# A change to a kernel

A Trainium2 kernel in raw Bass. Each change is traced through the code before it is run; then its result is given, and at the end why.

## The inputs

From the reference program:

~~~python
D_MODEL = 2048
BATCH = 1
SEQ = 256
DEPTH = 1
GLA_HEADS = 4
GLA_DK = (D_MODEL // 2) // GLA_HEADS
GLA_DV = D_MODEL // GLA_HEADS
GLA_GATE_RANK = 16
GLA_GATE_NORMALIZER = 16.0
GLA_CHUNK = 64
MLA_HEADS = 16
MLA_Q_RANK = D_MODEL // 4
MLA_KV_RANK = 512
MLA_NOPE = 128
MLA_ROPE = 64
MLA_V = 128
ROPE_THETA = 10000.0
Q_BLOCK = 128
FFN_HIDDEN = ((8 * D_MODEL // 3 + 255) // 256) * 256
NORM_EPS = 1e-6
N_MOD = 6
IN_WIDTHS = (GLA_HEADS * GLA_DK, GLA_HEADS * GLA_DK, GLA_HEADS * GLA_DV, GLA_HEADS * GLA_DV,
             GLA_GATE_RANK, MLA_Q_RANK, MLA_KV_RANK, MLA_ROPE, D_MODEL, D_MODEL)
IN_TOTAL = sum(IN_WIDTHS)
DEPTH_2 = 2
MEM_LEN = 256
HEAD_DIM = 128
MIX_W = D_MODEL
MEM_HEADS = 4
MEM_W = MEM_HEADS * HEAD_DIM
POOL_W = MIX_W - MEM_W
POOL_WINDOWS = (2, 4, 8, 16)
POOL_GROUPS = len(POOL_WINDOWS)
POOL_GC = POOL_W // POOL_GROUPS
NSA_W = MIX_W - MEM_W
NSA_HEADS = NSA_W // HEAD_DIM
NSA_KV_HEADS = 4
NSA_GROUP = NSA_HEADS // NSA_KV_HEADS
CMP_LEN = 32
def setup_inputs(seed=0):
    out = dict(first_inputs(seed))
    for name, value in second_inputs(seed + 1).items():
        if name != "x":
            out[name + "_2"] = value
    return out
def setup_inputs(seed=0):
    import zlib
    import numpy as np
    out = dict(_drawn_inputs(seed))
    spreads = {}
    factors = {'norm_mix_g': 8.0,
     'gla_onorm_g': 8.0,
     'mla_q_norm_g': 8.0,
     'mla_kv_norm_g': 8.0,
     'norm_ffn_g': 8.0,
     'mem_norm_g_2': 8.0,
     'a_pool_scale_2': 2.737,
     'kv_norm_g_2': 8.0,
     'cmp_pe_2': 4.339}
    for name, (base, spread) in spreads.items():
        noise = np.random.default_rng([zlib.crc32(name.encode()), seed]).standard_normal(out[name].shape)
        drawn = base * np.exp(spread * noise) if base else spread * noise
        out[name] = __import__('jax').numpy.asarray(drawn.astype(out[name].dtype))
    for name, factor in factors.items():
        out[name] = (out[name] * factor).astype(out[name].dtype)
    return out
~~~

## The kernel

This version passes the check below. Parts that the changes do not touch are left out, as marked.

~~~python
import math
from contextlib import ExitStack
import numpy as np
import concourse.bass as bass
from concourse import mybir
F32 = mybir.dt.float32
F32R = mybir.dt.float32r
I32 = mybir.dt.int32
ALU = mybir.AluOpType
ACT = mybir.ActivationFunctionType
AX = mybir.AxisListType
P = 128
S = 256
TT = S // P
D = 2048
DC = D // P
NT = 512
BLK = NT // P
EPS = 1e-6
GLA_H, GLA_DK, GLA_DV, RANK = 4, 256, 512, 16
LEVELS = 7
MLA_H, NOPE, ROPE, QR, KVR = 16, 128, 64, 512, 512
HALF_H = MLA_H // 2
FFN = 5632
FFN_PARTS = (6, 5)
MEM_H, HD = 4, 128
POOL_W, POOL_G, POOL_GC = 1536, 4, 384
NSA_H, NSA_G = 12, 4
CMP_LEN, CMP_STRIDE, CMP_HID = 32, 16, 256
NCMP = (S - CMP_LEN) // CMP_STRIDE + 1
# ... lines 31 to 52 left out
VECTORS = {}
# ... lines 54 to 65 left out
        at, w = CONST[name]
# ... lines 67 to 94 left out
class Product:
    def __init__(self, name, tiles, kp, kc=4, width=NT, split=True, mode="T", dmas=1, rider=0, late=False, across=False, flat=False):
        self.name, self.tiles, self.kp, self.kc, self.width = name, tiles, kp, kc, width
        self.split, self.mode, self.dmas, self.rider = split, mode, dmas, rider
        self.slots = kp + (kp // rider if rider else 0)
        for b in (2, 4):
            if (b * kp) % 4 == 0 and tiles % b == 0:
                break
        self.body, self.turns = (b, tiles // b) if tiles % b == 0 and (b * kp) % 4 == 0 else (tiles, 1)
        if late or flat:
            self.body, self.turns = tiles, 1
        self.order = [(tb, q) for tb in range(self.body) for q in range(kp)]
        if late:
            first = [(tb, q) for tb in range(2) for q in range(kp - 1)] + [(0, kp - 1), (1, kp - 1)]
            self.order = first + self.order[2 * kp:]
        if across:
            self.order = [(tb, q) for q in range(kp) for tb in range(tiles)]
# ... lines 112 to 117 stand in the diff
    return 1024 // STRIPS[s][1]
AHEAD_OF_ALL = [(0, 0)]
AFTER = {"mem_k0": [[(0, 1)], [(0, 2)], [(0, 3)], [(0, 4)]],
         "mem_v0": [[(0, 5)], [(0, 6)], [(0, 7)], [(1, 0), (1, 1)]],
# ... lines 122 to 137 left out
for _h, _n in enumerate(FFN_PARTS):
    PRODUCTS += [Product(f"ffn_in{_h}", 2 * _n, 4, mode="N", flat=True, rider=0 if _h else 4), Product(f"ffn_down{_h}", 4, _n, mode="N")]
PRODUCTS += [Product("pool_u", 3, 4), Product("pool_zu", 3, 4), Product("pool_qm", 1, 4), Product("pool_zm", 1, 4),
# ... lines 141 to 149 stand in the diff
             Product("nsa_zq", 3, 4), Product("nsa_qm", 1, 4), Product("nsa_zm", 1, 4),
             Product("nsa_out", 4, 4, mode="N", late=True)]
LAST_BY_HALVES = {"w_out": 1, "nsa_out": 2}
# ... lines 153 to 156 left out
G = {}
# ... lines 158 to 160 left out
USED = []
# ... lines 162 to 164 left out
def into_ring(kind, dmas, freed=1):
# ... lines 166 to 174 left out
_p = _s = _t = _d = 0
_a = STRIP_TILES
for _at in AHEAD_OF_ALL:
    strip_into_ring(*_at)
# ... lines 179 to 185 stand in the diff
        into_ring("ada" if _ada else "split" if _g.split else "plain", 1 if _ada else _g.dmas)
        for _at in AFTER[_g.name][_k] if _g.name in AFTER else ():
            strip_into_ring(*_at)
# ... lines 189 to 201 stand in the diff
    _g.precut = len(CUT_IN_NORM[_g.name][1]) if _g.name in CUT_IN_NORM else CUT_EARLY.get(_g.name, int(_g.first_ahead))
    G[_g.name] = _g
ADA_TILES = _a
class Norm:
    def __init__(self, name, n, split=True, sums="pairs", turns=False, tmp=False):
        self.name, self.n, self.split, self.sums, self.turns, self.tmp = name, n, split, sums, turns, tmp
# ... lines 208 to 212 left out
N = {}
_a = _c = _k = _m = _pl = _tm = _tu = _di = 0
for _g in NORMS:
    _g.k, _g.a0, _g.m0, _g.c0, _g.plain0, _g.tmp0, _g.turn0, _g.diag0 = _k, _a, _m, _c, _pl, _tm, _tu, _di
# ... lines 217 to 224 left out
    N[_g.name] = _g
# ... lines 226 to 234 left out
for _g in PRODUCTS:
    if _g.name in STEPS:
# ... lines 237 to 239 left out
class Steps:
    def __init__(self, eng, sem):
        self.eng, self.sem, self.n = eng, sem, 0
    def wait(self, ins):
        self.n += 1
        ins.then_inc(self.sem, 1)
        self.eng.wait_ge(self.sem, self.n)
def program(nc, A, out):
    with ExitStack() as ctx:
        def sem(name):
            return ctx.enter_context(nc.semaphore(name))
        base = (nc.sbuf_base + 63) // 64 * 64
        arena = ctx.enter_context(nc.sbuf_tensor("arena", [P, (nc.sbuf_usable_end - base - 64) // 4], F32))
        KB = 1024
        RAW, WHI, WLO, XB, HB, OB, BIG, SMALL = (k * KB for k in (0, 32, 48, 64, 80, 112, 144, 192))
        def at(name, off, shape, dt=F32):
            return nc.alloc_sbuf_tensor_at(name, shape, dt, offset=base + off)
# ... lines 257 to 262 stand in the diff
        o_hi = at("o_hi", OB, [P, DC, S], F32R)
        o_lo = at("o_lo", OB + 16 * KB, [P, DC, S], F32R)
        mem_rows = at("mem_rows", OB + 16 * KB, [P, TT, D])
# ... lines 266 to 330 left out
        kc = at("kc", BIG, [P, NSA_G, S])
        vc = at("vc", BIG + 4 * KB, [P, NSA_G, S])
        ks = at("ks", BIG + 8 * KB, [P, NSA_G, S])
        vs = at("vs", BIG + 12 * KB, [P, TT, NT])
        kw = at("kw", BIG + 16 * KB, [P, NSA_G, S])
# ... lines 336 to 346 stand in the diff
        small = [SMALL]
        def keep(name, shape, dt=F32):
            off = small[0]
# ... lines 350 to 377 left out
        tile_ps = [ctx.enter_context(nc.psum_tensor(f"tile_ps{i}", [P, 1024], F32)) for i in range(2)]
        misc_ps = [ctx.enter_context(nc.psum_tensor(f"misc_ps{i}", [P, 1024], F32)) for i in range(2)]
        bank = [misc_ps[i // 2][:, (i % 2) * 512:(i % 2 + 1) * 512] for i in range(4)]
# ... lines 381 to 384 left out
        def vec(name, i=0, n=1):
            a, _ = VECTORS[name]
            return cols[:, a + i:a + i + n]
        ident, ones = cst("ident"), cst("ones")
# ... lines 389 to 391 left out
        SCRATCH, SOURCE, DEST, GAIN = {}, {}, {}, {}
# ... lines 393 to 414 left out
        landed = [sem(f"landed{i}") for i in range(4)]
        cut_hi = sem("cut_hi")
        cut_lo = sem("cut_lo")
        piece_done = sem("piece_done")
# ... lines 419 to 453 left out
        gl_red, gl_o, gl_out = sem("gl_red"), sem("gl_o"), sem("gl_out")
        la_hi, la_lo, gla_rounded = sem("la_hi"), sem("la_lo"), sem("gla_rounded")
        ld_x_again = sem("ld_x_again")
# ... lines 457 to 463 stand in the diff
            return w.rearrange("(c p) n -> p c n", p=P)
        w_in = rows(A["w_in"][0])
        ada_w, w_out = rows(A["ada_w"][0]), rows(A["w_out"][0])
# ... lines 467 to 476 left out
        def ffn_cols(part):
            first = sum(FFN_PARTS[:part]) * NT
# ... lines 479 to 488 left out
        SRC = {"mem_k0": plain(mem_kv[0], 0), "mem_v0": plain(mem_kv[0], NT),
# ... lines 490 to 506 left out
        for n_, name in enumerate(("nsa_kc", "nsa_vc", "nsa_ks", "nsa_vs", "nsa_kw", "nsa_vw")):
# ... lines 508 to 516 left out
        def turns(eng, g, peel=False):
# ... lines 518 to 523 left out
        def do_next(steps):
            for do in steps:
                if do:
                    do()
                return
# ... lines 529 to 533 left out
        def in_groups(steps, sizes):
            at_ = [sum(sizes[:k]) for k in range(len(sizes))]
# ... lines 536 to 558 left out
        def placed(at_):
            return [at_.get(k) for k in range(max(at_) + 1)]
# ... lines 561 to 573 left out
        def tile_is_done(eng, g, i, tb):
            eng.wait_ge(piece_done, g.p0 + g.done_at[tb] + per(i, g.body * g.kp))
# ... lines 576 to 591 left out
        def strip_sums(s, n):
            base_ = bank[(3, 2, 3)[s]]
            part, b = n // (STRIPS[s][1] // P), n % (STRIPS[s][1] // P)
            at_ = part * DC + STRIPS[s][0] // P + b
            return base_[:, at_:at_ + 1]
        def psum_tile(g, tb):
            return tile_ps[(g.t0 + tb) % 2], taken[(g.t0 + tb) % 2]
        def pair_unit(h, tt, nk, scores, v, apart=1, **rest):
# ... lines 600 to 621 left out
        def nsa_units():
# ... lines 623 to 625 left out
            for h in range(0, NSA_H, 2):
                for tt in range(TT):
# ... lines 628 to 630 left out
                    at_ = slice(tt * NCMP, (tt + 1) * NCMP)
# ... lines 632 to 635 left out
                    for b, (k, v) in enumerate(((ks, vs), (kw, vw))):
                        units.append(pair_unit(
                            h, tt, nk, lambda h: [(nsa_q[:, h, q], k[:, group(h), 0:nk])],
                            lambda h: [v[:, j, gv(h)] for j in range(tt + 1)],
                            add=cst("causal")[:, 2 * P - nk:2 * P], gate=gate(1 + b), first=False, last=b == 1, **rest))
# ... lines 641 to 652 left out
        def _(sp):
            x_in, mem_in = A["x"][0], A["mem_2"][0]
            sp.dma_start(c_row[:], A["c"].rearrange("a (r p) -> (a r) p", p=P)).then_inc(ld_c, 16)
            sp.dma_start(const[:], A["const"]).then_inc(ld_const, 16)
            for tt in range(TT):
                sp.dma_start(mem_rows[:, tt], mem_in[tt * P:(tt + 1) * P]).then_inc(ld_mem[tt], 16)
            def free_slot(g, i, r):
# ... lines 660 to 667 stand in the diff
                    elif now:
                        sp.wait_ge(s_, BEFORE[kind][r - 3])
            def load_ada(g, i, tb, q):
                a, e, r = ada_place(g, tb, q)
                col = bass.ds(per(i, g.ada_tiles(g.body) * NT) + a * NT, NT)
                sp.dma_start(w_raw[r % 4][:].rearrange("p (c n) -> p c n", c=4),
                             ada_w[:, 4 * e:4 * e + 4, col]).then_inc(landed[r % 4], 16)
            def load_strip(s, n):
                r, (c0, w), nc_ = STRIP_RING[s, n], STRIPS[s], strip_chunks(s)
                if r >= 4:
                    free_slot(G["mem_k0"], 0, r)
                dst = w_raw[r % 4][:].rearrange("p (c a n) -> p c a n", c=nc_, a=2)
# ... lines 680 to 685 stand in the diff
                    for e, (tb, q) in enumerate(g.order):
                        free_slot(g, i, ring(g, tb, q))
                        slot = ring(g, tb, q) % 4
                        src = SRC[name](i, tb, g, q)
                        dst = w_raw[slot][:, 0:g.kc * g.width].rearrange("p (c n) -> p c n", c=g.kc)
                        parts = [(dst, src)]
                        if len(src.shape) == 4:
                            dst = dst.rearrange("p c (h e) -> p c h e", h=src.shape[2])
                            parts = [(dst[:, c], src[:, c]) for c in range(g.kc)]
                        elif name == "mla_kr":
                            parts = [(dst[:, :, k * ROPE:(k + 1) * ROPE], src) for k in range(2)]
                        assert len(parts) == g.dmas
                        for d_, s_ in parts:
                            sp.dma_start(d_, s_).then_inc(landed[slot], 16)
# ... lines 700 to 702 left out
                        if name in AFTER:
                            for s, n in AFTER[name][e]:
                                load_strip(s, n)
                            if name == "mem_k0" and e == 3:
                                sp.dma_start(x[:], x_in.rearrange("(t p) d -> p t d", p=P)).then_inc(ld_x, 16)
# ... lines 708 to 713 left out
            sp.wait_ge(piece_done, G["mem_v1"].p1)
            sp.dma_start(gk_w[0:RANK, :], A["gla_gk_w"][0]).then_inc(ld_gk, 16)
            sp.dma_start(gk_w[RANK:RANK + 1, :], A["gla_gk_b"]).then_inc(ld_gk, 16)
            load("gla_k")
            sp.dma_start(gla_const[:].rearrange("p a b c -> p (a b c)"), A["gla_const"]).then_inc(ld_gla, 16)
# ... lines 719 to 721 left out
            for hf in range(2):
                for name in ("mla_qn", "mla_qr", "mla_k", "mla_v"):
                    load(f"{name}{hf}")
            for name in ("mla_wo", "w_out", "ffn_in0", "ffn_down0", "ffn_in1", "ffn_down1",
# ... lines 726 to 733 stand in the diff
                tt, half = k // 2, k % 2
                sp.wait_ge(out_ready[half], tt + 1)
                cs = slice(half * (D // 2), (half + 1) * (D // 2))
                sp.dma_start(out[0, tt * P:(tt + 1) * P, cs], out_rows[:, tt, cs]).then_inc(st_out, 16)
            sp.wait_ge(st_out, 64)
            sp.wait_ge(st_mkv, 64)
        @block.gpsimd
        def _(pool):
            def mem_kv_load(i, after):
                pool.wait_ge(piece_done, G[after].p1)
# ... lines 744 to 754 left out
            def gate_to_row(i, part, mods):
# ... lines 756 to 759 left out
                if i == 0:
                    pool.wait_ge(piece_done, G["mla_wo"].p1)
# ... lines 762 to 767 left out
            pool.wait_ge(piece_done, G["gla_g"].p1)
# ... lines 769 to 771 left out
            pool.wait_ge(sw_turned, sum(FFN_PARTS))
            final_to_part(0)
            final_to_part(1)
            for tb in (2, 3):
                pool.wait_ge(row_gained, tb - 1)
                final_to_part(tb)
# ... lines 778 to 783 stand in the diff
        @block.tensor
        def _(pe):
            def mm(o, l, r, start, stop):
                return nc.tensor.matmul(o, l, r, start=start, stop=stop, skip_group_check=True)
            def product(name, x_hi, x_lo=None, ready=(), chunk_ready=None, between=(), peel=False):
                g, between = G[name], iter(between)
                for s_, v_ in ready:
                    pe.wait_ge(s_, v_)
                for i in turns(pe, g, peel):
                    for e_, (tb, q) in enumerate(g.order):
                        ps, tk = psum_tile(g, tb)
                        use = (g.t0 + tb) // 2
                        if use and q == 0:
                            pe.wait_ge(tk, use + per(i, g.body // 2))
                        if g.split:
                            s_ = g.s0 + e_
                            pe.wait_ge(cut_lo, s_ + 1 + per(i, g.body * g.kp))
                            slots = [w_hi[s_ % 2], w_lo[s_ % 2]]
                            passes = [(0, x_hi), (1, x_hi), (0, x_lo)]
                        else:
                            r = ring(g, tb, q)
                            pe.wait_ge(landed[r % 4], LANDED[r] + per(i, 16 * g.body * g.slots // 4))
                            slots, passes = [w_raw[r % 4]], [(0, x_hi)] + ([(0, x_lo)] if x_lo else [])
# ... lines 807 to 820 left out
                        for c in range(0 if by_halves else g.kc):
                            k = q * g.kc + c
                            begin, end = k == 0, k == g.kp * g.kc - 1
                            if tb == 0 and chunk_ready and (not peel or isinstance(i, int)):
                                for s_, v_ in chunk_ready(k):
                                    pe.wait_ge(s_, v_)
                            for a, (wi, xx) in enumerate(passes):
                                first, final = begin and a == 0, end and a == len(passes) - 1
                                xk = xx(tb, k)
                                if g.mode == "T":
                                    n = xk.shape[-1]
                                    pad = 1 if n == 1 else S
                                    for b in range((g.width + P - 1) // P):
                                        m = min(P, g.width - b * P)
                                        last = mm(ps[0:m, b * pad:b * pad + n], w[wi][:, c, b * P:b * P + m], xk,
                                                  first and (b * pad) % 512 == 0, final)
                                elif g.mode == "N":
# ... lines 838 to 845 stand in the diff
                                                  xk[:, gg * NCMP:(gg + 1) * NCMP], w[wi][:, c, :],
                                                  first and gg == 0, final)
                        last.then_inc(piece_done, 1)
# ... lines 849 to 854 stand in the diff
                pe.wait_ge(ada_done, 4 * (d + 1) + per(i, 4 * n))
                if d:
                    pe.wait_ge(ada_read, d + per(i, n))
# ... lines 858 to 867 left out
            def of(t, c0=0):
                return lambda tb, k: t[:, c0 + k, :]
# ... lines 870 to 916 left out
            def attention_steps(name, values=None):
                us, u0, f0 = UNITS[name], U0[name], FIN0[name]
                n, fins = len(us), [f0]
                def unit_step(s_):
                    if s_ + 1 < n:
                        e_ = s_ + 1
# ... lines 923 to 1103 left out
            for hf in range(2):
# ... lines 1105 to 1107 left out
                turn = rotations(f"mla_q{hf}", cst("rot_mla"), [mla_qr[:, c, :] for c in range(BLK)], f"mla_qr{hf}")
# ... lines 1109 to 1180 left out
                return [(taken[t % 2], t // 2 + 1)] if k % 3 == 0 else []
            product("pool_out", *o, chunk_ready=pooled_or_mem,
                    between=placed({**{k: do for k, do in enumerate([lambda: (mem_a_ready(), mem_a[0]())] + mem_a[1:])},
# ... lines 1184 to 1202 stand in the diff
            product("cmp_k2", of(hidden), ready=[(hid_ready, 1)])
            product("cmp_v2", of(hidden, 2))
            all_taken(pe, G["nsa_gl"])
# ... lines 1206 to 1213 left out
            in_zq, in_qm, in_zm, rest = nsa_woven(attention_steps("nsa"))
# ... lines 1215 to 1229 left out
        def _(act):
            own = Steps(act, act_step)
# ... lines 1232 to 1249 left out
            def cut(g, i, s_, p, r):
                act.wait_ge(landed[r % 4], LANDED[r] + per(i, 16 * g.body * g.slots // 4))
                if s_ >= 2:
                    act.wait_ge(piece_done, SPLIT_AT[s_ + i * g.body * g.kp - 2] + 1)
                for hf in halves(s_):
                    f(w_hi[s_ % 2][:, hf], w_raw[r % 4][:, hf], ACT.Copy).then_inc(cut_hi, 1)
# ... lines 1256 to 1262 left out
            held = []
            def let_go(cuts=None):
                while held and (cuts is None or held[0][0] <= cuts):
                    held.pop(0)[1]()
            def product(name, take=None, between=(), hold=False, later=()):
                g, between = G[name], iter(between)
                if g.split and not g.precut:
                    cut_first(g, 0)
                for i in range(g.turns):
                    for tb in range(g.body):
                        if g.split:
                            first = g.done_at[tb - 1] + 1 if tb else 1
                            for e in range(first, g.done_at[tb] + 1):
                                done = i == 0 and e < g.precut
                                if not done and not (e == g.body * g.kp and i == g.turns - 1 and not g.ahead):
                                    cut(g, i, g.s0 + e, g.p0 + e, ring_of(g, e))
                                let_go(e - first)
                                do_next(between)
                        let_go()
                        if take:
# ... lines 1283 to 1288 stand in the diff
                ps, tk = psum_tile(g, tb)
                tile_is_done(act, g, i, tb)
                take(i, tb, g, ps, tk)
            def copy_to(dst, func=ACT.Copy, scale=1.0, pre=()):
                def take(i, tb, g, ps, tk):
                    for s_, v_ in pre:
                        if tb == 0:
                            act.wait_ge(s_, v_)
                    d = dst(i, tb, g)
                    n = int(np.prod(d.shape[1:]))
                    src = ps[0:d.shape[0], 0:n]
                    if len(d.shape) == 3:
                        src = src.rearrange("p (a b) -> p a b", a=d.shape[1])
                    elif len(d.shape) == 4:
                        src = src.rearrange("p (a b c) -> p a b c", a=d.shape[1], b=d.shape[2])
                    f(d, src, func, scale=scale).then_inc(tk, 1)
                return take
            def chunks(t):
                return lambda i, tb, g: t[:, bass.ds(per(i, g.body * BLK) + tb * BLK, BLK), :]
# ... lines 1308 to 1332 left out
            def apply(name):
                n = N[name]
                cut_in_norm(name, -1)
                if n.split:
                    hi = DEST[name][0]
# ... lines 1338 to 1533 left out
            def latent_rows(name):
                n, dst = N[name], latent[name]
                def take(i, tb, g, ps, tk):
                    for tt in range(TT):
                        act.wait_ge(nm_sq, n.a0 + tt)
                        f(sq_out[:], ps[:, tt * NT:(tt + 1) * NT], ACT.Square, accum_out=row_var[:, tt:tt + 1]).then_inc(nm_sq, 1)
                    act.wait_ge(nm_var, n.k + 1)
                    f(row_rs[:, 0:TT], row_var[:, 0:TT], ACT.Sqrt).then_inc(nm_std, 1)
                    act.wait_ge(lat_root, 1 + (name == "ckv"))
                    act.wait_ge(piece_done, G["gla_wo"].p1)
                    for tt in range(TT):
                        last = f(dst[:, tt, :], ps[:, tt * NT:(tt + 1) * NT], ACT.Copy, scale=row_rs[:, tt:tt + 1])
                    last.then_inc(tk, 1)
                return take
            def latent_high(name):
                act.wait_ge(lat_turned, 1 + (name == "ckv"))
                hi = DEST[name][0]
# ... lines 1551 to 1566 left out
            def merged_high(tb):
                act.wait_ge(wo_turned, tb + 1)
                f(h_hi[:, BLK * tb:BLK * tb + BLK, :], misc_ps[0][:].rearrange("p (a b) -> p a b", a=BLK),
                  ACT.Copy).then_inc(wo_high, 1)
# ... lines 1571 to 1574 left out
            def silu_gate(part):
                def take(i, tb, g, ps, tk):
                    if tb % 2:
                        return
                    n = pairs_before(part) + tb // 2
                    if n:
                        act.wait_ge(sw_turned, n)
                    f(o_tmp[:, 0, :], ps[:], ACT.Silu).then_inc(tk, 1)
                return take
# ... lines 1584 to 1590 stand in the diff
            def spread_out(k):
                act.wait_ge(rs_spread, k + 1)
                f(rstd[:], bank[2][:, 0:S], ACT.Copy).then_inc(rs_ready, 1)
            def silu_tile(z):
                def later(tb, g):
# ... lines 1596 to 1598 left out
                    f(d, d, ACT.Silu).then_inc(z_gate, 1)
                return later
            def scaled_rows(dst):
                def take(i, tb, g, ps, tk):
                    for tt in range(TT):
                        last = f(dst[:, tt, :], ps[:, tt * NT:(tt + 1) * NT], ACT.Copy, scale=row_rs[:, tt:tt + 1])
                    last.then_inc(tk, 1)
                return take
# ... lines 1607 to 1632 left out
            def z_high(n_):
                act.wait_ge(zp_sum, n_ + 1)
                f(z_hi[n_][:], z_pe[:], ACT.Copy).then_inc(zp_hi, 1)
            product("nsa_ks", between=[None, None, None, lambda: z_high(0)])
            product("nsa_vs", scaled_rows(vs), between=[None, None, None, lambda: z_high(1)])
            def scale_x(tb):
                if tb >= 2:
                    act.wait_ge(row_turned, 2 * BLK + tb - 1)
                for tt in range(TT):
                    last = f(x_scaled[tb % 2][:, tt, :], x[:, tt, tb * NT:(tb + 1) * NT], ACT.Copy, scale=row_rs[:, tt:tt + 1])
                last.then_inc(xs_ready, 1)
            def nsa_high(tb):
# ... lines 1645 to 1660 stand in the diff
            product("cmp_k2", copy_to(lambda i, tb, g: k_cmp[:, :]))
            product("cmp_v2", copy_to(lambda i, tb, g: v_cmp[:, :]))
            in_zq, in_qm, in_zm, rest = nsa_woven(attention_steps("nsa"))
            product("nsa_zq", copy_to(chunks(silu_z), ACT.Silu), between=[None] * 4 + in_zq)
# ... lines 1665 to 1669 left out
        def _(dve):
            v = nc.vector
            own = Steps(dve, dve_step)
            def f32(t):
                return t.bitcast(F32)
            def cut(g, i, s_, p, r):
                for e, hf in enumerate(halves(s_)):
                    dve.wait_ge(cut_hi, 2 * s_ + e + 1 + per(i, 2 * g.body * g.kp))
                    ins = v.tensor_tensor(w_lo[s_ % 2][:, hf], w_raw[r % 4][:, hf], f32(w_hi[s_ % 2][:, hf]), ALU.subtract)
                ins.then_inc(cut_lo, 1)
# ... lines 1680 to 1688 left out
            held = []
            def let_go():
                while held:
                    held.pop(0)()
            def product(name, take=None, between=(), hold=False):
# ... lines 1694 to 1696 left out
                for i in range(g.turns):
                    for tb in range(g.body):
                        if g.split:
                            first = g.done_at[tb - 1] + 1 if tb else 1
                            for e in range(first, g.done_at[tb] + 1):
# ... lines 1702 to 1709 left out
                                if e == first:
                                    let_go()
                                do_next(between)
# ... lines 1713 to 1718 stand in the diff
            def read_ada(d):
                if d < ada_reads[0]:
                    return
# ... lines 1722 to 1724 left out
                v.tensor_reduce(mod[:, BLK * a:BLK * a + BLK], in_chunks(bank[3]), AX.X, ALU.add).then_inc(ada_read, 1)
            def ada_piece(g, i, tb, q):
# ... lines 1727 to 1730 left out
                dve.wait_ge(landed[r % 4], LANDED[r] + per(i, 16 * g.body * g.slots // 4))
# ... lines 1732 to 1735 left out
                for c in range(4):
# ... lines 1737 to 1739 left out
                    else:
# ... lines 1741 to 1744 left out
                        ins = v.scalar_tensor_tensor(acc, w[:, c, :], c_act[:, k:k + 1], acc, ALU.mult, ALU.add)
# ... lines 1746 to 1749 left out
            def strip_piece(s, n):
# ... lines 1751 to 1756 left out
                for c in range(nc_):
# ... lines 1758 to 1760 left out
                    else:
                        dve.wait_ge(strip_step, ops + c)
                        ins = v.scalar_tensor_tensor(acc, w[:, c, :], c_act[:, k:k + 1], acc, ALU.mult, ALU.add)
# ... lines 1764 to 1837 left out
            def apply(name, between=(), before={}):
# ... lines 1839 to 1851 left out
                for c in range(n.n + 1):
                    if c in before:
                        before[c]()
                    if c < n.n:
# ... lines 1856 to 1859 left out
                        if shift is None and n.turns:
                            ins = v.scalar_tensor_tensor(tmp[:, c % 2, :], turned_chunk(name, c), gain[:, c:c + 1], rstd[:],
# ... lines 1862 to 1894 left out
            def turn_key_heads(name, t, j):
                if j == 0:
                    all_taken(dve, G[name])
                turn_heads(t[0:32, 2 * j:2 * j + 2, :])
# ... lines 1899 to 1925 left out
                            z_tile = G["nsa_zq"].t0 + (u["chunk"] + u["apart"]) // BLK
# ... lines 1927 to 2233 left out
            def residual_low(name, tb):
                n = N[name]
                for c in range(BLK):
                    k = BLK * tb + c
                    if c % 2 == 0:
                        dve.wait_ge(nm_hi, n.c0 + k + 2)
                    src = misc_ps[tb % 2 if name == "nsa" else 0]
                    v.scalar_tensor_tensor(h_lo[:, k, :], src[:, c * S:(c + 1) * S], GAIN[name][:, k:k + 1],
                                           f32(h_hi[:, k, :]), ALU.mult, ALU.subtract).then_inc(nm_lo, 1)
            def by_root(dst, norms):
                def take(i, tb, g, ps, tk):
                    tile_is_done(dve, g, i, tb)
                    dve.wait_ge(rs_ready, norms)
                    v.tensor_tensor(dst(tb), in_chunks(ps[:]), rstd[:].unsqueeze(1).broadcast_to([P, BLK, S]),
                                    ALU.mult).then_inc(tk, 1)
                return take
            def four(t):
                return lambda tb: t[:, BLK * tb:BLK * tb + BLK, :]
            def pair_low(part, j):
                dve.wait_ge(sw_high, pairs_before(part) + j + 1)
                at_ = slice(BLK * j, BLK * j + BLK)
# ... lines 2255 to 2277 left out
            def centre(g_):
# ... lines 2279 to 2283 left out
                ins = v.scalar_tensor_tensor(run_b[:, cs, :], s_[:, cs, :], 0.5 ** (g_ + 1), u_t[:, cs, :],
# ... lines 2285 to 2296 left out
            def pool_take(i, tb, g, ps, tk):
# ... lines 2298 to 2302 left out
                for c in range(3):
                    cc = 3 * tb + c
                    ins = v.scalar_tensor_tensor(t[:, c, :], ps[:, c * S:(c + 1) * S], vec("a_pool_scale_2", cc),
# ... lines 2306 to 2315 left out
            def z_sum(n_, a):
                if a == 0:
                    if n_:
                        dve.wait_ge(zp_ready, n_)
                    all_taken(dve, G[("nsa_kc", "nsa_vc")[n_]])
                z = (kc, vc)[n_][:].rearrange("p g (n b) -> p b g n", b=CMP_STRIDE)[:, :, :, a:a + NCMP]
                for gg in range(NSA_G):
                    pe_ = vec("cmp_pe_2", n_ * CMP_LEN + 16 * a, 16).unsqueeze(2).broadcast_to([P, 16, NCMP])
                    ins = v.tensor_tensor(z_pe[:, 16 * a:16 * a + 16, gg * NCMP:(gg + 1) * NCMP], z[:, :, gg, :],
                                          pe_, ALU.add)
                if a:
                    ins.then_inc(zp_sum, 1)
            def z_low(n_):
                dve.wait_ge(zp_hi, n_ + 1)
                v.tensor_tensor(z_lo[n_][:], z_pe[:], f32(z_hi[n_][:]), ALU.subtract).then_inc(zp_ready, 1)
            product("nsa_kc", by_root(four(kc), 2), hold=True,
                    between=placed({0: lambda: residual_low("kv", 3), 2: lambda: row_roots(N["kv"])}))
# ... lines 2333 to 2343 stand in the diff
            product("nsa_gl")
            cut_first(G["nsa_zq"], 0)
            product("cmp_k2")
            product("cmp_v2")
            def gates_out():
                dve.wait_ge(gates_turned, 1)
                v.tensor_copy(gates[:], bank[3][:, 0:TT * 3 * NSA_H].rearrange("p (a b) -> p a b", a=TT)).then_inc(gates_ready, 1)
            in_zq, in_qm, in_zm, rest = nsa_woven(attention_steps("nsa"))
# ... lines 2352 to 2376 left out
~~~

## The check

Each version is built for the chip and then run in the instruction-level simulator with its race detector on. The run must end, and the outputs must be finite and agree with the reference within bounds. A version can fail by a data race, a semaphore race, a deadlock, NaN or inf, wrong values, a read of memory that it has not written, or a refusal by the build. The simulator fills memory that was never written with NaN and refuses most reads of bytes that still belong to an earlier tile.

## Change 1, to the kernel above

~~~diff
--- before.py
+++ after.py
@@ -112,6 +112,21 @@
         self.done_at = [self.order.index((tb, kp - 1)) + 1 for tb in range(self.body)]
     def ada_tiles(self, n):
         return n // self.rider if self.rider else 0
+class Pair:
+    def __init__(self, name, parts, turn):
+        self.name, self.parts, self.turn = name, parts, turn
+        self.split, self.rider, self.turns, self.dmas = True, 0, 1, 1
+        self.tiles = self.body = len(parts)
+        self.kp = self.slots = sum(p.kp for p in parts) // len(parts)
+        n, self.pieces = [0] * len(parts), []
+        for k in turn:
+            self.pieces.append((parts[k], n[k]))
+            n[k] += 1
+            if n[k] == parts[k].kp:
+                parts[k].done_at = [len(self.pieces)]
+        assert n == [p.kp for p in parts]
+    def ada_tiles(self, n):
+        return 0
 STRIPS = ((0, 512), (512, 1024), (1536, 512))
 STRIP_TILES = 8
 def strip_chunks(s):
@@ -141,9 +156,10 @@
              Product("pool_w", 4, 1, kc=3, width=POOL_GC), Product("pool_out", 4, 4, mode="N", late=True),
              Product("nsa_kc", 1, 4), Product("nsa_vc", 1, 4),
              Product("nsa_ks", 1, 4), Product("nsa_vs", 1, 4, mode="N"),
-             Product("nsa_kw", 1, 4), Product("nsa_vw", 1, 4, mode="N"),
-             Product("cmp_k1", 1, 4, kc=8, width=CMP_HID, mode="R"),
-             Product("cmp_v1", 1, 4, kc=8, width=CMP_HID, mode="R"),
+             Pair("kw_and_k1", (Product("nsa_kw", 1, 4), Product("cmp_k1", 1, 4, kc=8, width=CMP_HID, mode="R")),
+                  (0, 1, 0, 1, 0, 1, 1, 0)),
+             Pair("vw_and_v1", (Product("nsa_vw", 1, 4, mode="N"), Product("cmp_v1", 1, 4, kc=8, width=CMP_HID, mode="R")),
+                  (0, 1, 0, 1, 0, 1, 1, 0)),
              Product("nsa_q", 3, 4), Product("nsa_gl", 1, 1, kc=16, width=P),
              Product("cmp_k2", 1, 1, kc=2, width=HD, split=False),
              Product("cmp_v2", 1, 1, kc=2, width=HD, split=False, mode="C"),
@@ -179,7 +195,8 @@
 for _i, _g in enumerate(PRODUCTS):
     _g.r0, _g.p0, _g.s0, _g.t0, _g.a0, _g.d0 = len(LANDED), _p, _s, _t, _a, _d
     _g.at = []
-    for _k in range(_g.tiles * _g.slots):
+    _pair = isinstance(_g, Pair)
+    for _k in range(len(_g.pieces) if _pair else _g.tiles * _g.slots):
         _ada = _g.rider > 0 and _k % (_g.rider + 1) == _g.rider
         if not _ada:
             _g.at.append(len(LANDED))
@@ -189,13 +206,16 @@
     _g.at.append(len(LANDED))
     if _g.split:
         SPLIT_AT += range(_p, _p + _g.tiles * _g.kp)
-        USED += [_g.kc * _g.width] * (_g.tiles * _g.kp)
+        USED += [_q.kc * _q.width for _q, _ in _g.pieces] if _pair else [_g.kc * _g.width] * (_g.tiles * _g.kp)
     _p += _g.tiles * _g.kp
     _s += _g.tiles * _g.kp * _g.split
     _t += _g.tiles
     _a += _g.ada_tiles(_g.tiles)
     _d += _g.ada_tiles(_g.tiles)
     _g.p1, _g.t1 = _p, _t
+    for _k, _q in enumerate(_g.parts if _pair else ()):
+        _q.p0, _q.p1, _q.t0, _q.t1 = _g.p0, _p, _g.t0 + _k, _g.t0 + _k + 1
+        G[_q.name] = _q
     _next = PRODUCTS[_i + 1] if _i + 1 < len(PRODUCTS) else None
     _g.ahead = bool(_g.split and _next and _next.split and (_g.turns == 1 or _next.dmas == 1))
     _g.first_ahead = _i > 0 and PRODUCTS[_i - 1].ahead
@@ -257,6 +277,7 @@
         w_raw = [at(f"w_raw{i}", RAW + 8 * KB * i, [P, 2048]) for i in range(4)]
         w_hi = [at(f"w_hi{i}", WHI + 8 * KB * i, [P, 2048], F32R) for i in range(2)]
         w_lo = [at(f"w_lo{i}", WLO + 8 * KB * i, [P, 2048], F32R) for i in range(2)]
+        w_both = [at(f"w_both{i}", WHI + 8 * KB * i, [P, 2, 4096], F32R) for i in range(2)]
         x = at("x", XB, [P, TT, D])
         h_hi = at("h_hi", HB, [P, DC, S], F32R)
         h_lo = at("h_lo", HB + 16 * KB, [P, DC, S], F32R)
@@ -336,11 +357,10 @@
         vw = at("vw", BIG + 20 * KB, [P, TT, NT])
         nsa_q = at("nsa_q", BIG + 24 * KB, [P, NSA_H, S])
         z_pe = at("z_pe", OB, [P, CMP_LEN, NSA_G * NCMP])
-        z_hi = [at(f"z_hi{i}", BIG + (24, 40)[i] * KB, [P, CMP_LEN, NSA_G * NCMP], F32R) for i in range(2)]
-        z_lo = [at("z_lo0", BIG + 32 * KB, [P, CMP_LEN, NSA_G * NCMP], F32R),
-                at("z_lo1", OB + 16 * KB, [P, CMP_LEN, NSA_G * NCMP], F32R)]
+        z_both = [at("z_both0", BIG + 24 * KB, [P, CMP_LEN, P], F32R), at("z_both1", OB + 16 * KB, [P, CMP_LEN, P], F32R)]
+        z_hi, z_lo = ([t[:, :, 64 * k:64 * k + NSA_G * NCMP] for t in z_both] for k in range(2))
         hidden = at("hidden", OB + 8 * KB, [P, 4, NSA_G * NCMP])
-        hid_rows = at("hid_rows", OB + 24 * KB, [NSA_G * NCMP, 2, CMP_HID])
+        hid_rows = at("hid_rows", BIG + 40 * KB, [P, 2, CMP_HID])
         gate_rows = at("gate_rows", OB + 26 * KB, [3 * NSA_H, S])
         v_cmp = at("v_cmp", OB + 30 * KB, [NCMP, NSA_G * HD])
         out_rows = at("out_rows", BIG + 16 * KB, [P, TT, D])
@@ -457,7 +477,7 @@
         at_s, at_masked, at_max, at_exp = sem("at_s"), sem("at_masked"), sem("at_max"), sem("at_exp")
         at_p, at_t, at_pt, at_o, at_fin = (sem(f"at_{n}") for n in ("p", "t", "pt", "o", "fin"))
         pl_t, pl_hi, pl_lo = sem("pl_t"), sem("pl_hi"), sem("pl_lo")
-        zp_sum, zp_hi, zp_ready = sem("zp_sum"), sem("zp_hi"), sem("zp_ready")
+        zp_sum, zp_hi, zp_ready, zp_pad = sem("zp_sum"), sem("zp_hi"), sem("zp_ready"), sem("zp_pad")
         hid_turned, hid_ready = sem("hid_turned"), sem("hid_ready")
         gates_turned, gates_ready = sem("gates_turned"), sem("gates_ready")
         def rows(w):
@@ -660,8 +680,8 @@
                 for kind, s_, n in (("split", cut_lo, g.body * g.kp * g.split),
                                     ("plain", piece_done, g.body * g.kp), ("ada", ada_done, 4 * g.ada_tiles(g.body)),
                                     ("strip", strip_step, 0)):
-                    r1 = r + g.body * g.slots
                     now = r >= 4 and KIND[r - 4] == kind
+                    r1 = r + (g.body * g.slots if g.turns > 1 else 0)
                     later = g.turns > 1 and KIND[r1 - 4] == kind
                     if later:
                         sp.wait_ge(s_, max(BEFORE[kind][r - 3] * now, BEFORE[kind][r1 - 3] - n) + per(i, n))
@@ -680,6 +700,13 @@
                 src = ada_w[:, :, 0:2 * D].rearrange("p c (a n) -> p c a n", a=2)[:, :, :, c0:c0 + w]
                 for c in range(nc_):
                     sp.dma_start(dst[:, c], src[:, n * nc_ + c]).then_inc(landed[r % 4], 16)
+            def load_pair(name):
+                g = G[name]
+                for e, (part, q) in enumerate(g.pieces):
+                    r = g.at[e]
+                    free_slot(g, 0, r)
+                    sp.dma_start(w_raw[r % 4][:, 0:part.kc * part.width].rearrange("p (c n) -> p c n", c=part.kc),
+                                 SRC[part.name](0, 0, part, q)).then_inc(landed[r % 4], 16)
             def load(name):
                 g = G[name]
                 for i in turns(sp, g):
@@ -726,8 +753,11 @@
                          "pool_u", "pool_zu", "pool_qm", "pool_zm"):
                 load(name)
             load("pool_w")
-            for name in ("pool_out", "nsa_kc", "nsa_vc", "nsa_ks", "nsa_vs", "nsa_kw", "nsa_vw",
-                         "cmp_k1", "cmp_v1", "nsa_q", "nsa_gl", "cmp_k2", "cmp_v2", "nsa_zq", "nsa_qm", "nsa_zm"):
+            for name in ("pool_out", "nsa_kc", "nsa_vc", "nsa_ks", "nsa_vs"):
+                load(name)
+            load_pair("kw_and_k1")
+            load_pair("vw_and_v1")
+            for name in ("nsa_q", "nsa_gl", "cmp_k2", "cmp_v2", "nsa_zq", "nsa_qm", "nsa_zm"):
                 load(name)
             load("nsa_out")
             for k in range(4):
@@ -778,6 +808,9 @@
             mem_kv_load(0, "pool_zm")
             pool.wait_ge(at_o, U0["mem_a"] + len(UNITS["mem_a"]))
             positions(1, "positions_2")
+            pool.wait_ge(piece_done, G["pool_out"].p1)
+            for n_ in range(2):
+                pool.memset(z_both[n_][:, :, NSA_G * NCMP:64].bitcast(F32), 0.0).then_inc(zp_pad, 1)
             mem_kv_load(1, "nsa_zm")
             pool.wait_ge(piece_done, G["nsa_zm"].p1)
             pool.dma_start(final_row[:], A["final_g_2"].unsqueeze(0).broadcast_to([P, D])).then_inc(ld_final, 16)
@@ -838,8 +871,6 @@
                                     for tt in range(TT):
                                         last = mm(ps[:, tt * 512:tt * 512 + g.width],
                                                   xk[:, tt * P:(tt + 1) * P], w[wi][:, c, 0:g.width], first, final)
-                                elif g.mode == "R":
-                                    last = mm(ps[0:NSA_G * NCMP, 0:g.width], xk, w[wi][:, c, :], first, final)
                                 else:
                                     for gg in range(NSA_G):
                                         last = mm(ps[0:NCMP, gg * HD:(gg + 1) * HD],
@@ -849,6 +880,35 @@
                         do_next(between)
                         if g.rider and q == g.kp - 1 and (tb + 1) % g.rider == 0:
                             ada_total(g, i, tb)
+            def side_by_side(name, operands, ready=(), between=()):
+                g, between = G[name], iter(between)
+                for e_, (part, q) in enumerate(g.pieces):
+                    ps, tk = psum_tile(part, 0)
+                    if q == 0:
+                        pe.wait_ge(tk, part.t0 // 2)
+                        for s_, v_ in ready if part.mode == "R" else ():
+                            pe.wait_ge(s_, v_)
+                    s_ = g.s0 + e_
+                    pe.wait_ge(cut_lo, s_ + 1)
+                    hi, lo = (t[s_ % 2][:, 0:part.kc * part.width].rearrange("p (c n) -> p c n", c=part.kc) for t in (w_hi, w_lo))
+                    for c in range(part.kc):
+                        k = q * part.kc + c
+                        begin, end = k == 0, k == part.kp * part.kc - 1
+                        if part.mode == "R":
+                            last = mm(ps[0:64 + NSA_G * NCMP, 0:2 * CMP_HID], operands[1][:, k, 0:64 + NSA_G * NCMP],
+                                      w_both[s_ % 2][:, :, c * CMP_HID:(c + 1) * CMP_HID], begin, end)
+                            continue
+                        x_hi, x_lo = (t[:, k, :] for t in operands[0])
+                        for a, (w, x_) in enumerate(((hi, x_hi), (lo, x_hi), (hi, x_lo))):
+                            first, final = begin and a == 0, end and a == 2
+                            if part.mode == "T":
+                                for b in range(BLK):
+                                    last = mm(ps[:, b * S:(b + 1) * S], w[:, c, b * P:(b + 1) * P], x_, first and b % 2 == 0, final)
+                            else:
+                                for tt in range(TT):
+                                    last = mm(ps[:, tt * NT:(tt + 1) * NT], x_[:, tt * P:(tt + 1) * P], w[:, c, :], first, final)
+                    last.then_inc(piece_done, 1)
+                    do_next(between)
             def ada_total(g, i, tb):
                 a, n = g.a0 + tb // g.rider, g.ada_tiles(g.body)
                 d = a - g.a0 + g.d0
@@ -1184,19 +1244,22 @@
                                     **{k: lambda tb=tb: turn_residual("kv", tb) for tb, k in enumerate((9, 11, 14))}}))
             product("nsa_kc", *h, chunk_ready=as_normed("kv"),
                     between=placed({0: lambda: turn_residual("kv", 3), 3: lambda: spread_roots("kv")}))
-            for name in ("vc", "ks", "vs", "kw"):
+            for name in ("vc", "ks", "vs"):
                 product(f"nsa_{name}", *h)
+            side_by_side("kw_and_k1", ((h_hi, h_lo), z_both[0]), ready=[(zp_ready, 1), (zp_pad, 2)])
             turn_x_scaled = [lambda tb=tb: turn_residual("nsa", tb) for tb in range(BLK)]
-            product("nsa_vw", *h, between=turn_x_scaled)
-            for n_, kv in enumerate("kv"):
-                product(f"cmp_{kv}1", of(z_hi[n_]), of(z_lo[n_]), ready=[(zp_ready, n_ + 1)])
+            side_by_side("vw_and_v1", ((h_hi, h_lo), z_both[1]), ready=[(zp_ready, 2)],
+                 between=[turn_x_scaled[0], None, turn_x_scaled[1], None, turn_x_scaled[2], None, None, turn_x_scaled[3]])
             def turn_hidden():
                 all_taken(pe, G["cmp_v1"])
                 n60 = NSA_G * NCMP
                 for n_ in range(2):
                     for j in range(2):
-                        last = nc.tensor.transpose(bank[0][:, (2 * n_ + j) * n60:(2 * n_ + j + 1) * n60],
-                                                   hid_rows[:, n_, j * P:(j + 1) * P], ident[0:n60, 0:n60])
+                        at_ = 2 * n_ + j
+                        for part in (0, 64):
+                            rows_ = slice(part, part + n60)
+                            last = mm(bank[0][:, at_ * n60:(at_ + 1) * n60], hid_rows[rows_, n_, j * P:(j + 1) * P],
+                                      ident[rows_, rows_], at_ == 0 and part == 0, part == 64)
                 last.then_inc(hid_turned, 1)
             product("nsa_q", *h, chunk_ready=as_normed("nsa"), between=placed({3: turn_hidden}))
             product("nsa_gl", *h)
@@ -1283,6 +1346,18 @@
                             held.append((0, lambda i=i, tb=tb: take_tile(g, take, i, tb)))
                         for k, do in enumerate(later):
                             held.append((k + 1, lambda i=i, tb=tb, do=do: do(i * g.body + tb, g)))
+                if not hold:
+                    let_go()
+            def side_by_side(name, takes, between=(), hold=False):
+                g, between = G[name], iter(between)
+                assert g.precut == 1
+                for e in range(1, len(g.pieces) + 1):
+                    cut(g, 0, g.s0 + e, g.p0 + e, g.at[e])
+                    let_go()
+                    do_next(between)
+                    for part, take in zip(g.parts, takes):
+                        if part.done_at[0] == e and take:
+                            held.append((0, lambda part=part, take=take: take_tile(part, take, 0, 0)))
                 if not hold:
                     let_go()
             def take_tile(g, take, i, tb):
@@ -1584,7 +1659,7 @@
             def residual_high(name, tb):
                 act.wait_ge(row_turned, BLK * ("pool", "kv", "nsa").index(name) + tb + 1)
                 if name == "nsa":
-                    act.wait_ge(piece_done, G["nsa_vw"].p0 + tb + 1)
+                    act.wait_ge(piece_done, G["vw_and_v1"].p0 + (1, 3, 5, 8)[tb])
                 for c in range(BLK):
                     k = BLK * tb + c
                     f(h_hi[:, k, :], misc_ps[tb % 2 if name == "nsa" else 0][:, c * S:(c + 1) * S], ACT.Copy, scale=GAIN[name][:, k:k + 1]).then_inc(nm_hi, 1)
@@ -1645,16 +1720,14 @@
                 residual_high("nsa", tb)
                 if tb < 2:
                     scale_x(tb + 2)
-            product("nsa_kw", between=placed({2: lambda: scale_x(0), 3: lambda: scale_x(1)}))
-            product("nsa_vw", scaled_rows(vw), between=placed({tb + 1: lambda tb=tb: nsa_high(tb) for tb in range(3)}))
+            side_by_side("kw_and_k1", (None, None), between=placed({4: lambda: scale_x(0), 6: lambda: scale_x(1)}))
+            side_by_side("vw_and_v1", (scaled_rows(vw), None), hold=True,
+                 between=placed({2: lambda: nsa_high(0), 4: lambda: nsa_high(1), 6: lambda: nsa_high(2)}))
             n60 = NSA_G * NCMP
-            for n_, kv in enumerate("kv"):
-                product(f"cmp_{kv}1", copy_to(lambda i, tb, g: hid_rows[:, n_, :], ACT.Silu),
-                        between=() if n_ else [lambda: nsa_high(3)])
             def copy_hidden():
                 act.wait_ge(hid_turned, 1)
-                f(hidden[:], bank[0][:, 0:4 * n60].rearrange("p (a b) -> p a b", a=4), ACT.Copy).then_inc(hid_ready, 1)
-            product("nsa_q", copy_to(chunks(nsa_q)), between=placed({4: copy_hidden}))
+                f(hidden[:], bank[0][:, 0:4 * n60].rearrange("p (a b) -> p a b", a=4), ACT.Silu).then_inc(hid_ready, 1)
+            product("nsa_q", copy_to(chunks(nsa_q)), between=placed({0: lambda: nsa_high(3), 4: copy_hidden}))
             product("nsa_gl", copy_to(lambda i, tb, g: gate_rows[:, :], ACT.Sigmoid), hold=True)
             cut_first(G["nsa_zq"], 0)
             let_go()
@@ -1713,6 +1786,17 @@
                         let_go()
                         if take:
                             held.append(lambda i=i, tb=tb: take(i, tb, g, *psum_tile(g, tb)))
+                if not hold:
+                    let_go()
+            def side_by_side(name, takes, between=(), hold=False):
+                g, between = G[name], iter(between)
+                for e in range(1, len(g.pieces) + 1):
+                    cut(g, 0, g.s0 + e, g.p0 + e, g.at[e])
+                    let_go()
+                    do_next(between)
+                    for part, take in zip(g.parts, takes):
+                        if part.done_at[0] == e and take:
+                            held.append(lambda part=part, take=take: take(0, 0, part, *psum_tile(part, 0)))
                 if not hold:
                     let_go()
             ada_reads = [0]
@@ -2333,11 +2417,18 @@
             product("nsa_vc", by_root(four(vc), 2))
             product("nsa_ks", by_root(four(ks), 2), between=[None, lambda: z_sum(0, 0), lambda: z_sum(0, 1)])
             product("nsa_vs", between=[lambda: z_low(0), lambda: z_sum(1, 0), lambda: z_sum(1, 1)])
-            product("nsa_kw", by_root(four(kw), 2), between=[lambda: z_low(1)])
-            product("nsa_vw", between=placed({tb + 1: lambda tb=tb: residual_low("nsa", tb) for tb in range(3)}))
-            product("cmp_k1", between=[lambda: residual_low("nsa", 3)])
-            product("cmp_v1")
-            product("nsa_q", between=placed({**{2 * i_ + j: lambda name=name, t=t, j=j: turn_key_heads(name, t, j)
+            def hidden_sum(n_):
+                def take(i, tb, g, ps, tk):
+                    tile_is_done(dve, g, i, tb)
+                    rows_ = slice(0, 64 + NSA_G * NCMP)
+                    own.wait(v.tensor_copy(hid_rows[rows_, n_, :], ps[rows_, 0:CMP_HID]))
+                    v.tensor_tensor(hid_rows[rows_, n_, :], hid_rows[rows_, n_, :], ps[rows_, CMP_HID:2 * CMP_HID], ALU.add).then_inc(tk, 1)
+                return take
+            side_by_side("kw_and_k1", (by_root(four(kw), 2), hidden_sum(0)), between=[lambda: z_low(1)], hold=True)
+            side_by_side("vw_and_v1", (None, hidden_sum(1)), hold=True,
+                 between=placed({2 * tb + 2: lambda tb=tb: residual_low("nsa", tb) for tb in range(3)}))
+            product("nsa_q", between=placed({**{2 * i_ + j: lambda name=name, t=t, j=j: (residual_low("nsa", 3) if (name, j) == ("nsa_ks", 0) else None,
+                                                                                         turn_key_heads(name, t, j))
                                                 for i_, (name, t) in enumerate((("nsa_ks", ks), ("nsa_kw", kw))) for j in range(2)},
                                              **{4 * tb + 6 + j: lambda tb=tb, j=j: turn_query_heads(tb, j)
                                                 for tb in range(2) for j in range(2)}}))
~~~

### Trace

1. Hunks in order.
- `Pair`: interleaves two products' pieces by `turn`; sets `done_at` on the parts.
- `PRODUCTS`: pairs `kw_and_k1`, `vw_and_v1`.
- Set-up loop: ring slots, `USED`, the parts' `p0, p1, t0, t1`.
- `w_both`: `[P, 2, 4096]` view at `WHI + 8 KB * i`.
- `z_both`, strided `z_hi`/`z_lo`; `hid_rows` moves to `BIG + 40 KB`, 128 partitions.
- Semaphore `zp_pad`.
- `free_slot`: `r1`; `load_pair`; load order.
- GpSimd memset of `z_both` columns 60:64.
- PE: mode R removed from `product`, `side_by_side` added, `turn_hidden` becomes matmuls into `bank[0]`.
- ACT: `side_by_side`, `residual_high` thresholds, Silu moves to `copy_hidden`.
- DVE: `side_by_side`, `hidden_sum`, `residual_low("nsa", 3)` moves into `nsa_q`.

2. Piece order. `turn = (0,1,0,1,0,1,1,0)` gives kw0, k1_0, kw1, k1_1, kw2, k1_2, k1_3, kw3. `done_at` is 7 for the R part and 8 for kw/vw. `kp = 4`, `tiles = 2`, so `_p` grows by 8 per pair, as the four old products grew it by 16 together. `free_slot` with `turns == 1` gives `r1 = r`, `later` false.

3. Does `w_both` address the right bytes? A row is 2 × 4096 × 4 = 32 KB. Index `[:, 0, 0:2048]` starts at 32 + 8i KB, which is `w_hi[i]`. Index `[:, 1, 0:2048]` starts 16 KB later, 48 + 8i KB, which is `w_lo[i]`. Columns `c * 256` up to 2048 stay inside both. `w_both1` spans 40 to 72 KB, over the start of `x` at 64 KB, but the reads end at 64 KB. The bytes are written under the names `w_hi`, `w_lo`. Fixed aliases of the arena already pass data between names (`at` everywhere); how the simulator treats this alias is not printed. Order: `pe.wait_ge(cut_lo, s_ + 1)`, and DVE's `cut` waits `cut_hi` first.

4. The R matmul. Stationary `[128, 124]`, moving `[128, 2, 256]` = 512 columns, output `ps[0:124, 0:512]`, one bank, start partition 0. Rows 0:60 hold z_hi·w_hi | z_hi·w_lo, rows 64:124 z_lo·w_hi | z_lo·w_lo. Rows 60:64 come from the pad columns, zeroed under `zp_pad >= 2`. Columns 124:128 are never read. `begin` at k = 0 opens the group; the other part of the pair uses the other `tile_ps`, since `t0` differs by one.

5. Is the memset ordered? `z_both0` covers BIG+24 to +40 KB, `z_both1` OB+16 to +32 KB, which is `o_lo`, read by `pool_out`. `pool.wait_ge(piece_done, G["pool_out"].p1)` closes that. ACT's `z_high` and DVE's `z_low` write columns 0:60 and 64:124, disjoint from 60:64. The second pair does not wait on `zp_pad`, but PE passed that wait in the first. Later writers: ACT's `nsa_q` take (BIG+24) follows `tile_is_done` of `nsa_q`, after both pairs; `gate_rows` and `v_cmp` inside `z_both1` are written after `nsa_gl` and `cmp_v2` tiles finish. A memset through an F32 bitcast into an F32R tile is new; the Trainium skill does not say whether it is refused.

6. PSUM hand-over. Let T be `t0` of kw: k1 = T+1, vw = T+2, v1 = T+3, nsa_q = T+4 to T+6. Each tile has one taker: DVE for kw, k1, v1, ACT for vw. `pe.wait_ge(tk, part.t0 // 2)` matches `use`. DVE queues k1's take after cut e = 7 and runs it after cut e = 8; it waits `piece_done >= p0+7`, and for k1's last piece PE needs only `cut_lo`. PE's vw0 needs kw's take and the cut e = 8 made ahead; DVE's cut e = 1 needs ACT's, which waits the piece two back, k1-pair piece 7 (kw3). No cycle.

7. `hidden_sum`. `own.wait` separates the copy from the add; the add has one PSUM input and one SBUF input, both from partition 0. `hid_rows` at BIG+40 to +42 KB lies past `nsa_q` (24 to 36 KB) and `z_both0`; old `z_hi1` used it, written earlier than this write.

8. `residual_high` thresholds against h reads. `nsa_high(tb)` overwrites h chunks 4tb..4tb+3, read by vw piece q = tb, at positions 0, 2, 4, 7, done at counts 1, 3, 5, 8: these match `(1, 3, 5, 8)`. ACT runs `nsa_high(0)` after cut e = 3, needing PE's turn after piece 0; `scale_x(2)` then feeds PE's turn after piece 4. `nsa_high(1)` after e = 5 feeds `scale_x(3)`, turned after piece 7. `nsa_high(2)` follows e = 7. DVE's `residual_low` sits after the same cuts. `nsa_high(3)` follows ACT's cut e = 1 of `nsa_q`, which waits vw piece 7, and `let_go` runs `scaled_rows(vw)` before it. All waits can be met. The wait lines of `turn_residual` are left out.

9. Does `turn_hidden` collide with `residual_low("nsa", 3)`? That reads `misc_ps[1]`; `bank[0]` is `misc_ps[0]`. Reads of `misc_ps[0]` for tb = 2 precede DVE's v1 take, which `all_taken(pe, G["cmp_v1"])` covers, and DVE's low waits on ACT's high. k1's take is earlier on DVE's queue. Closed.

10. The new `turn_hidden` matmuls. `part = 0`: operands at partitions 0:60. `part = 64`: `hid_rows[64:124, ...]` and `ident[64:124, 64:124]`. Both write `bank[0][:, at_*60:(at_+1)*60]`, all 128 partitions. Flags: start only at `at_ = 0, part = 0`, clearing the bank's bits; later `part = 0` matmuls overwrite, `part = 64` adds. The arithmetic is right: hi + lo, then Silu in `copy_hidden`. The Trainium skill, TensorE: Matmul & The Clock Gate, states that the row tile comes from the operands' start partition, and that distinct row groups run concurrently. So the two matmuls sit in row tiles 0 and 64, K = 60 each. The Trainium skill, PSUM — Partial Sum Buffer, states that different row tiles may not access one bank at once, that software must synchronise them, and that such writes raise the collision error. Between `part = 0` and `part = 64` no semaphore stands; only `last.then_inc(hid_turned, 1)` follows the eighth. The old transposes all used `ident[0:n60, 0:n60]`, a single row tile. Queue order does not keep these apart: a bank conflict on `bank[0]`, on every pair.

11. Remaining. `placed` keys on DVE's `nsa_q` are unchanged; `turn_key_heads("nsa_kw")` calls `all_taken` for kw, whose take ran on DVE earlier. ACT's `assert g.precut == 1` follows from `first_ahead`, as `nsa_vs` and the first pair are split and `ahead`; the `CUT_EARLY` table is left out.

12. Weighing. Counts, flags and thresholds agree in steps 2 to 9. A refusal over the `w_both` alias or the F32R memset rests on unseen behaviour. The fault shown by printed lines is step 10: eight back-to-back matmuls alternating row tiles 0 and 64 into one bank with no wait, present on every schedule. The forecast is a PSUM bank conflict reported as a race in `turn_hidden`.

Verdict before the run: it fails with a data race (chance of passing: 36 in 100).

### Result

The version read memory that it had not written, or went out of bounds.

~~~text
RuntimeError: Attempt to read data for sbuf tensor w_both1_58 (id: 16) accessed memory that's potentially conflicting with
  - w_hi1_54 (line 276, 
~~~

## Trying a fix

The message, cut after "line 276,", refuses a read of w_both1 because its bytes conflict with w_hi1. ACT's cut writes w_hi[s_ % 2] and DVE's writes w_lo[s_ % 2]; nothing ever writes w_both. The change's `w_both = ...` line allocates a third set of tensors over those bytes: w_both1 starts at 32 + 8 = 40 KB, exactly where w_hi1 starts. The R matmul in side_by_side then reads w_both[s_ % 2] while the bytes still belong to the cut's tensor; semaphores cannot alter that. Step 3 located the alias but left its treatment open. A repair must give writer and reader one owner. One 32 KB tensor with w_hi, w_lo and w_both as views keeps every address and the single wide matmul, and no longer reaches into x. z_both is already shared through views.

~~~diff
--- before.py
+++ after.py
@@ -276,7 +276,7 @@
             return nc.alloc_sbuf_tensor_at(name, shape, dt, offset=base + off)
         w_raw = [at(f"w_raw{i}", RAW + 8 * KB * i, [P, 2048]) for i in range(4)]
-        w_hi = [at(f"w_hi{i}", WHI + 8 * KB * i, [P, 2048], F32R) for i in range(2)]
-        w_lo = [at(f"w_lo{i}", WLO + 8 * KB * i, [P, 2048], F32R) for i in range(2)]
-        w_both = [at(f"w_both{i}", WHI + 8 * KB * i, [P, 2, 4096], F32R) for i in range(2)]
+        w_cut = at("w_cut", WHI, [P, 2, 4096], F32R)
+        w_both = [w_cut[:, :, 2048 * i:2048 * (i + 1)] for i in range(2)]
+        w_hi, w_lo = ([w_cut[:, k, 2048 * i:2048 * (i + 1)] for i in range(2)] for k in range(2))
         x = at("x", XB, [P, TT, D])
         h_hi = at("h_hi", HB, [P, DC, S], F32R)
~~~

The cuts and the R matmul now use one tensor, so the refused read has its own writer. Plane 0 is 32 to 48 KB and plane 1 is 48 to 64 KB, the old addresses, so space and counts stay. Risks are a left-out line that needs w_hi or w_lo as a handle, a left-out tenant of these bytes, a race check coarser than the strided views, and later faults the refusal hid, among them step 10's row tiles. Passing is more likely than not. Chance of passing: 73 in 100.

The patched version failed with a data race.

~~~text
PsumBankConflict: PSUM bank conflict (core 0): PE WRITE(misc_ps0) and the earlier PE WRITE(misc_ps0) both use PSUM bank 4, partitions 0-31, and nothing orders them: the earlier instruction is PE instruction #12211 and engine PE is only synchronized with PE instructions through #12114. PSUM collision: two Tensor Engine matmuls from different row tiles (stationary operands at SBUF partitions 0 and 64, tiling mode 64x128) write the same PSUM bank quadrant (partitions 0-127 and 0-127) without ordering. The PE array runs different row tiles of one tiling mode concurrently; on trn2 this is NRT error 1004 (PSUM_COLLISION) at 4 or more fp32 columns per matmul and silently wrong sums at 1-2 columns. Order the two with a semaphore wait, or put them on different banks. (neuron-cc's scheduler fences such pairs, in a pass concourse does not run; Tile serializes the accesses to each PSUM bank.)
[cut]
~~~

### A second try, on top of the first

The w_both refusal is gone; the first cause held, and the refusal hid the fault that step 10 found. The message, cut at its end, names two TensorE writes to misc_ps0, bank 4, from stationary operands at partitions 0 and 64 in tiling mode 64x128: in turn_hidden, `hid_rows[rows_, ...]` alternates rows 0:60 and 64:124 into bank[0]. The change's `for part in (0, 64)` loop set it off, and only the eighth matmul signals. The repair must order the row tiles or avoid the second. Stationary rows 0:124 do the latter: ident[0:124, 0:60] selects rows 0:60, ident[0:124, 64:124] selects rows 64:124. Rows 60:64 hold finite values, written by hidden_sum over 0:124, and meet zeros. Semaphores between eight matmuls would add counts; this adds none. No other printed matmul starts at partition 64.

~~~diff
--- before.py
+++ after.py
@@ -1258,7 +1258,6 @@
                         at_ = 2 * n_ + j
                         for part in (0, 64):
-                            rows_ = slice(part, part + n60)
-                            last = mm(bank[0][:, at_ * n60:(at_ + 1) * n60], hid_rows[rows_, n_, j * P:(j + 1) * P],
-                                      ident[rows_, rows_], at_ == 0 and part == 0, part == 64)
+                            last = mm(bank[0][:, at_ * n60:(at_ + 1) * n60], hid_rows[0:64 + n60, n_, j * P:(j + 1) * P],
+                                      ident[0:64 + n60, part:part + n60], at_ == 0 and part == 0, part == 64)
                 last.then_inc(hid_turned, 1)
             product("nsa_q", *h, chunk_ready=as_normed("nsa"), between=placed({3: turn_hidden}))
~~~

All eight matmuls now start at partition 0 with K = 124, so one row tile writes bank[0] in queue order. Outputs, flags and the hid_turned count are unchanged, and each sum is still the high row plus the low row. The pad rows are finite because the zeroed z_both columns make PSUM rows 60:64 zero. The remaining risk is a later fault in nsa_q or the woven attention, or values out of bounds; passing is likely. Chance of passing: 80 in 100.

The patched version passed the check.

The pass, not run on a chip, bears out both repairs together; no run tested the second without the first. The second cures its fault: all eight matmuls start at partition 0, so queue order suffices on `bank[0]` and no wait is added. Given up is the overlap of row tiles 0 and 64, which one bank does not allow. The first moves no byte; `w_hi`, `w_lo` and `w_both` become views of one tensor. The second try named only two ways out, ordering the row tiles or avoiding the second; the message names a third, different banks, which here would leave the two parts of each sum to be added afterwards. The check reports nothing else in the patched version.

## Why change 1 failed

Two rules decide the case. The check's description gives the first: most reads are refused where the bytes still belong to an earlier tile. Before the change, the cuts were read under the names that ACT's and DVE's `cut` had written. On a chip this is a checker matter only: the bytes are right and `pe.wait_ge(cut_lo, s_ + 1)` orders the read. This was not run on a chip.

The second is in the Trainium skill, PSUM — Partial Sum Buffer: TensorE writes from different row tiles of one tiling mode into one bank and quadrant need synchronising by software. Queue order does not supply that. Before the change, `turn_hidden` transposed through `ident[0:n60, 0:n60]`, so its writes to `bank[0]` came from a single row tile. This fault is not a checker matter: by that page the collision is error 1004 on the chip at four or more fp32 columns per matmul, and each matmul here writes 60.

The trace in hindsight. Step 3 reached the first fault and let it go. It stated "The bytes are written under the names `w_hi`, `w_lo`", which is true, then added "Fixed aliases of the arena already pass data between names (`at` everywhere)", which went unchecked. A printed alias such as `mem_rows` over `o_lo` is written under its own name, by a DMA, so it reuses the space and is no example of passing data between names. The check's text already printed the rule on such reads, so step 3's "how the simulator treats this alias is not printed" was false, and so was step 12's "rests on unseen behaviour" for the `w_both` alias. A search for writers of `w_both` finds none.

The ranking also missed the order: the refused read falls in the first pair, before `turn_hidden` runs inside `nsa_q`. Step 10 was right about its own fault, as the run of the first try showed, but that fault came second. The patched version has neither.

To carry over. When a change adds a tensor at an offset that overlaps existing ones in order to read them in a new shape, list the writers under the new name. Where the bytes to be read still belong to the earlier tensor, as they do when nothing writes the new name, the simulator refuses most reads, the R matmul's here included, however right the addresses and waits are. When two faults are found, ask which the run reaches first.
